# A change to a kernel

A Trainium2 kernel in Tile. Each change is traced through the code before it is run; then its result is given, and at the end why.

## The inputs

From the reference program:

~~~python
D_MODEL = 1024
BATCH = 1
SEQ = 1024
DEPTH = 2
DEC_BATCH = 8
DEC_SEQ = 8
PAST_LEN = 8192
PAGE_SIZE = 128
N_MIXERS = 2
N_HGRN = (DEPTH + 1) // 2
N_RWKV = DEPTH // 2
MIX_W = D_MODEL
HG_HEADS = 8
HG_DK = MIX_W // HG_HEADS
HG_DV = MIX_W // HG_HEADS
HG_CHUNK = 64
RW_N = 64
RW_HEADS = MIX_W // RW_N
RW_DECAY_LORA = 64
RW_ICL_LORA = 64
RW_VRES_LORA = 32
RW_LNX_EPS = 64e-5
MEM_LEN = 256
X_HEADS = 4
X_DH = 128
CROSS_W = X_HEADS * X_DH
BRANCH_W = MIX_W + CROSS_W
IN_COLS = 3 * MIX_W + CROSS_W + BRANCH_W
NORM_EPS = 1e-6
LOG_FLOOR = 1e-30
kernel_name = 'hgrn2_rwkv7_memxattn_decode_step'
F32 = jnp.float32
_first_inputs = setup_inputs
_narrow_inputs = setup_inputs
~~~

The reference program's inputs, by name, type and shape:

~~~text
x_prompt: float32 [1, 1024, 1024]
x_sample: float32 [8, 8, 1024]
mem_prompt: float32 [1, 256, 1024]
state_hgrn: float32 [1, 8, 8, 128, 128]
state_rwkv: float32 [1, 8, 16, 64, 64]
state_shift: float32 [1, 8, 1024]
cache_mem_k: float32 [2, 8, 256, 4, 128]
cache_mem_v: float32 [2, 8, 256, 4, 128]
norm_g: float32 [2, 1024]
w_in: float32 [2, 1024, 5120]
w_out: float32 [2, 1536, 1024]
mem_norm_g: float32 [2, 1024]
w_mem_kv: float32 [2, 1024, 1024]
hg_lb: float32 [1, 1024]
hg_onorm_g: float32 [1, 128]
rw_mu: float32 [1, 5, 1024]
rw_w0: float32 [1, 1024]
rw_w1: float32 [1, 1024, 64]
rw_w2: float32 [1, 64, 1024]
rw_a0: float32 [1, 1024]
rw_a1: float32 [1, 1024, 64]
rw_a2: float32 [1, 64, 1024]
rw_v0: float32 [0, 1024]
rw_v1: float32 [0, 1024, 32]
rw_v2: float32 [0, 32, 1024]
rw_kk: float32 [1, 1024]
rw_ka: float32 [1, 1024]
rw_rk: float32 [1, 16, 64]
rw_lnx_g: float32 [1, 1024]
rw_lnx_b: float32 [1, 1024]
final_g: float32 [1024]
~~~

## The kernel

This version passes the check below. Parts that the changes do not touch are left out, as marked.

~~~python
import math
from contextlib import ExitStack
import concourse.bass as bass
import concourse.tile as tile
from concourse import mybir
from concourse.masks import make_identity
from concourse._compat import with_exitstack
F32 = mybir.dt.float32
F32R = mybir.dt.float32r
I32 = mybir.dt.int32
AF = mybir.ActivationFunctionType
ALU = mybir.AluOpType
AX = mybir.AxisListType
PSUM = bass.MemoryType.PSUM
# ... lines 15 to 20 left out
T = TP + TS
KT = D // 128
NTT = 9
PCS = [(0, 384), (384, 384), (768, 320)]
# ... lines 25 to 36 left out
PLAN, PLAN2 = [[(x[0], int(x[1:])) for x in l.split()] for l in (
# ... lines 38 to 40 left out
ENG = dict(wm="gpsimd", um="gpsimd", vb="gpsimd", om="gpsimd", oa="gpsimd", bk0="gpsimd", bk1="vector", arA="gpsimd", arR="gpsimd", bx="vector", de="vector", ys="gpsimd", yr="vector", arC="gpsimd", sm="gpsimd", sa="vector", snm="vector", sna="vector", bkt="scalar", xm="scalar", ye="scalar")
# ... lines 42 to 69 left out
def setup(ctx, tc, g):
# ... lines 71 to 76 left out
    def open_psum(ng=3):
        g.psr.close()
        g.psg = g.psr.enter_context(tc.tile_pool(name="psg", bufs=ng, space=PSUM, reuse_waits="tile"))
        g.psm = g.psr.enter_context(tc.tile_pool(name="psm", bufs=8 - ng, space=PSUM, reuse_waits="tile"))
    g.open_psum = open_psum
    open_psum()
    g.sm = ctx.enter_context(tc.tile_pool(name="sm", bufs=6))
    c = g.cst
    g.ident = c.tile([128, 128], F32, name="ident")
    make_identity(nc, g.ident)
    g.mixT = g.dram.tile([BW, T], F32, name="mixT")
    g.brT = g.dram.tile([BW, T], F32, name="brT")
    g.x1 = g.dram.tile([T, D], F32, name="x1")
    g.vtk = g.dram.tile([T, D], F32, name="vtk0")
    g.kv1 = [g.dram.tile([128, XH, MEM], F32, name=f"kv1{j}") for j in range(2)]
    es = ExitStack()
    vp = es.enter_context(tc.tile_pool(name="vrp", bufs=1))
    vr = vp.tile([128, 128], F32, name="vrows")
    srcs = [g.norm_g.rearrange("a (k p) -> (a k) p", p=128),
            g.mem_norm_g.rearrange("a (k p) -> (a k) p", p=128),
            g.rw_mu.rearrange("o a (k p) -> (o a k) p", p=128),
            g.rw_w0.rearrange("a (k p) -> (a k) p", p=128),
            g.rw_a0.rearrange("a (k p) -> (a k) p", p=128),
            g.rw_kk.rearrange("a (k p) -> (a k) p", p=128),
            g.rw_ka.rearrange("a (k p) -> (a k) p", p=128),
            g.rw_rk.rearrange("a (k h) p -> (a k) (h p)", h=2),
            g.rw_lnx_g.rearrange("a (k p) -> (a k) p", p=128),
            g.rw_lnx_b.rearrange("a (k p) -> (a k) p", p=128)]
    names = ["ng", "mg", "mu", "w0", "a0", "kk", "ka", "rk", "lg", "lb"]
    r = 0
    g.vo = {}
    for nm, s in zip(names, srcs):
        n = s.shape[0]
        nc.sync.dma_start(out=vr[r:r + n, :], in_=s)
        g.vo[nm] = r
        r += n
    pv = g.psm.tile([128, 512], F32, name="pv", tag="m")
    nc.tensor.transpose(pv[:, :128], vr, g.ident)
    g.vec = c.tile([128, 128], F32, name="vec")
    nc.vector.tensor_copy(g.vec, pv[:, :128])
    sh = vp.tile([64, 128], F32, name="sh")
    nc.sync.dma_start(out=sh, in_=g.state_shift[0].rearrange("b (k p) -> (b k) p", p=128))
    pv = g.psm.tile([128, 64], F32, name="psh", tag="m")
    nc.tensor.transpose(pv, sh, g.ident[:64, :64])
    g.shT = c.tile([128, 64], F32, name="shT")
    nc.vector.tensor_copy(g.shT, pv)
    g.omu = c.tile([128, 48], F32, name="omu")
    nc.vector.tensor_scalar(g.omu, g.vec[:, g.vo["mu"]:g.vo["mu"] + 48], -1.0, 1.0, op0=ALU.mult, op1=ALU.add)
    es.close()
    g.onorm = c.tile([128, 1], F32, name="onorm")
    nc.gpsimd.dma_start(out=g.onorm, in_=g.hg_onorm_g.rearrange("a p -> p a"))
def pool(g, name, bufs, side="left"):
    return g.tc.tile_pool(name=name, bufs=bufs, side=side, reuse_waits="tile")
def sigmoid_ps(g, s, ps):
    nc = g.nc
    nc.vector.tensor_scalar(s, ps, -EXTOP, None, op0=ALU.max)
    nc.scalar.activation(s, s, AF.Exp, scale=-1.0)
    nc.scalar.activation(s, s, AF.Ln, bias=1.0)
    nc.scalar.activation(s, s, AF.Exp, scale=-1.0)
def vcol(g, nm, i):
    o = g.vo[nm] + i
    return g.vec[:, o:o + 1]
def rstd_of(g, ss, n, scale, eps, p=128, sm=None):
    nc = g.nc
    sm, w = (sm, 16) if sm else (g.sm, 9)
    v = sm.tile([128, w], F32, name="rv", tag="rv")
    nc.vector.tensor_scalar(v[:p, :n], ss, scale, eps, op0=ALU.mult, op1=ALU.add)
    y = sm.tile([128, w], F32, name="ry", tag="ry")
# ... lines 145 to 154 stand in the diff
    ss = g.sm.tile([128, 8], F32, name="ss", tag="ss")
    nc.scalar.activation(xs[:p], x[:p], AF.Square, accum_out=ss[:p, 0:1])
    r = rstd_of(g, ss[:p, 0:1], 1, 1.0 / D, EPS, p)
    nc.vector.tensor_scalar(xs[:p], x[:p], r, None, op0=ALU.mult)
def split(g, hi, lo, src, ehi="act", elo="pool"):
    nc = g.nc
    if ehi == "act":
        nc.scalar.activation(hi, src, AF.Copy)
    else:
        nc.vector.tensor_copy(hi, src)
    (nc.gpsimd if elo == "pool" else nc.vector).tensor_sub(lo, src, hi.bitcast(F32))
def load_w(g, pool, src, w, kt=KT, elo="pool", raws=2):
    nc = g.nc
    hi = pool.tile([128, kt, w], F32R, name="whi", tag="whi")
    lo = pool.tile([128, kt, w], F32R, name="wlo", tag="wlo")
    raw = pool.tile([128, kt, w], F32, name="wraw", tag="wraw", bufs=raws)
    nc.sync.dma_start(out=raw, in_=src.rearrange("(k p) c -> p k c", p=128))
    split(g, hi, lo, raw, elo=elo)
    return hi, lo
def mm3(g, out, ah, al, bh, bl, first, last):
    nc = g.nc
    nc.tensor.matmul(out, ah, bh, start=first, stop=False)
    nc.tensor.matmul(out, ah, bl, start=False, stop=False)
    nc.tensor.matmul(out, al, bh, start=False, stop=last)
def gemm_cm(g, w, xh, xl, pieces, evac, m=128, c0=0):
    wh, wl = w
    nk = wh.shape[1]
    for t0, n in pieces:
        ps = g.psg.tile([128, 512], F32, name="pg", tag="g")
        for k in range(nk):
            mm3(g, ps[:m, :n], wh[:, k, c0:c0 + m], wl[:, k, c0:c0 + m],
                xh(k)[:, t0:t0 + n], xl(k)[:, t0:t0 + n], k == 0, k == nk - 1)
        evac(ps[:m, :n], t0, n)
def gemm_ko(g, w, xh, xl, evac):
    nc = g.nc
    wh, wl = w
    nk = wh.shape[1]
    ps = [g.psg.tile([128, 512], F32, name="pg", tag="g") for _ in PCS]
    for k in range(nk):
        for a, x, first, last in ((wh, xh, k == 0, False), (wh, xl, False, False), (wl, xh, False, k == nk - 1)):
            for z, (t0, n) in zip(ps, PCS):
                nc.tensor.matmul(z[:, :n], a[:, k], x(k)[:, t0:t0 + n], start=first, stop=last)
    for z, (t0, n) in zip(ps, PCS):
        evac(z[:, :n], t0, n)
def build_hT(g, xsrc, layer, hi, lo, sp):
    nc = g.nc
    gb = g.vec[:, g.vo["ng"] + layer * KT:g.vo["ng"] + (layer + 1) * KT]
    for i in range(NTT):
        p = rows(i)
        x = sp.tile([128, D], F32, name="xin", tag="xin", bufs=4)
        nc.sync.dma_start(out=x[:p], in_=xsrc(i))
        xs = sp.tile([128, D], F32, name="xs", tag="xs", bufs=2)
        norm_rows(g, xs, x, p)
        h = sp.tile([128, KT, 128], F32, name="hf", tag="hf", bufs=2)
        for b in range(2):
            ps = g.psm.tile([128, 4, 128], F32, name="pt", tag="m")
            for j in range(4):
                k = 4 * b + j
                nc.tensor.transpose(ps[:, j, :p], xs[:p, 128 * k:128 * k + 128], g.ident[:p, :p])
            nc.vector.tensor_tensor(h[:, 4 * b:4 * b + 4, :p], ps[:, :, :p],
                                    gb[:, 4 * b:4 * b + 4, None].to_broadcast([128, 4, p]), op=ALU.mult)
        sl = (slice(None), slice(None), slice(128 * i, 128 * i + p))
        split(g, hi[sl], lo[sl], h[:, :, :p], elo="dve")
def memory_kv(g, mp, sp, kT0, v0):
    nc = g.nc
    xs = [sp("mxs")[:, :D] for _ in range(2)]
# ... lines 221 to 224 left out
    for layer in range(2):
# ... lines 226 to 228 left out
        for i in range(2):
            h = sp("mx")[:, :D].rearrange("p (k t) -> p k t", t=128)
            for b in range(2):
                ps = g.psm.tile([128, 4, 128], F32, name="pt", tag="m")
# ... lines 233 to 235 left out
                nc.vector.tensor_tensor(h[:, 4 * b:4 * b + 4], ps, gb[:, 4 * b:4 * b + 4, None].to_broadcast([128, 4, 128]),
                                        op=ALU.mult)
            sl = (slice(None), slice(None), slice(128 * i, 128 * i + 128))
            split(g, mh[sl], ml[sl], h)
# ... lines 240 to 251 left out
        for src, dst, out in ((kT, ko, g.o_ck), (vT, v, g.o_cv)):
            for i in range(2):
                ps = g.psm.tile([128, 4, 128], F32, name="pt", tag="m")
# ... lines 255 to 261 left out
def softmax_rows(g, pool, ps, nblk, layer, rowmask=None):
# ... lines 263 to 266 left out
    nm = g.sm.tile([128, 2], F32, name="nm", tag="nm")
    nc.vector.tensor_scalar(nm[:, :nblk], mx[:, :nblk], -QS, None, op0=ALU.mult)
    sm = g.sm.tile([128, 2], F32, name="smx", tag="smx")
    for b in range(nblk):
        nc.scalar.activation(P[:, b, :], ps[:, b, :], AF.Exp, bias=nm[:, b:b + 1], scale=QS,
                             accum_out=sm[:, b:b + 1])
    ri = g.sm.tile([128, 2], F32, name="ri", tag="ri")
    nc.vector.reciprocal(ri[:, :nblk], sm[:, :nblk])
    if rowmask is not None:
        nc.vector.tensor_mul(ri[:, :nblk], ri[:, :nblk], rowmask)
    for b in range(nblk):
        nc.vector.tensor_scalar(P[:, b, :], P[:, b, :], ri[:, b:b + 1], None, op0=ALU.mult)
# ... lines 279 to 281 left out
    ps = g.psx.tile([128, 2, MEM], F32, name="pxs", tag="x")
# ... lines 283 to 295 left out
class Cross:
    def __init__(self, g, layer, xh, xl, xk, xc, kT=None, v=None):
        self.g, self.layer, self.xh, self.xl, self.xk, self.xc = g, layer, xh, xl, xk, xc
        place = lambda t, nm: (t or xk.tile([128, 1024], F32, name=nm))[:, :1024]
# ... lines 300 to 315 left out
    def sample(self, bs, sp):
        g, nc, pool, layer = self.g, self.g.nc, self.xc, self.layer
        grp, bb, n = bs[0] // 4, bs[0] % 4, len(bs)
        ts = slice(32 * grp, 32 * grp + 32)
        ps = g.psx.tile([128, n, MEM], F32, name="pss", tag="x")
        vcs = []
        for x, b in enumerate(bs):
# ... lines 323 to 359 left out
def hgrn_masks(g, c):
    nc = g.nc
    si = c.tile([128, 32], I32, name="si")
    ti = c.tile([128, 32], I32, name="ti")
    xi = c.tile([128, 32], I32, name="xi")
    nc.gpsimd.iota(si, pattern=[[0, 32]], base=0, channel_multiplier=1)
    nc.gpsimd.iota(ti, pattern=[[1, 32]], base=0, channel_multiplier=0)
    nc.vector.tensor_scalar(si, si, 31, None, op0=ALU.bitwise_and)
# ... lines 368 to 373 left out
    base = c.tile([128, 32], F32, name="mbase")
    nc.vector.tensor_mul(base, a, u)
    lev = c.tile([128, 4, 32], I32, name="mlev")
    for n, h in enumerate((2, 4, 8, 16)):
# ... lines 378 to 381 left out
    return base, lev
def batch_masks(g):
    nc, c = g.nc, g.cst
    with pool(g, "bmt", 1) as tmp:
        pi, bi, t = (tmp.tile([128, 8], I32, name=nm) for nm in ("pi", "bi", "pq"))
        nc.gpsimd.iota(pi, pattern=[[0, 8]], base=0, channel_multiplier=1)
        nc.gpsimd.iota(bi, pattern=[[1, 8]], base=0, channel_multiplier=0)
        nc.vector.tensor_scalar(t, pi, 63, 3, op0=ALU.bitwise_and, op1=ALU.logical_shift_right)
        g.blk = c.tile([128, 8], F32, name="blk")
        nc.vector.tensor_tensor(g.blk, t, bi, op=ALU.is_equal)
        nc.vector.tensor_scalar(t, pi, 31, 3, op0=ALU.bitwise_and, op1=ALU.logical_shift_right)
        g.bmask = c.tile([128, 8], F32, name="bmask")
        nc.vector.tensor_tensor(g.bmask, t, bi, op=ALU.is_equal)
def hgrn_layer(ctx, g):
# ... lines 396 to 421 left out
    with pool(g, "xk", 1, "right") as xk:
        cr = Cross(g, 0, xh, xl, xk, None)
        with pool(g, "mem", 2, "right") as mp, pool(g, "ms", 8, "right") as ms:
            memory_kv(g, mp, lambda nm: slot(ms, nm), cr.kT, cr.v)
# ... lines 426 to 429 left out
        with pool(g, "hm", 1, "right") as hm, pool(g, "h2", 1, "right") as h2, pool(g, "xc", 1, "right") as xc, \
                pool(g, "hq", 1, "right") as hq, pool(g, "hs", BF["hs"], "right") as hs:
            cr.xc = xc
            hslot = lambda nm, b=0: hs.tile([128, 1024], F32, name=nm, tag="s")
# ... lines 434 to 438 left out
            def gate(j, ms):
# ... lines 440 to 444 left out
                def ev(ps, t0, n):
                    m, c = ms[t0 // 512], slice(t0 % 512, t0 % 512 + n)
# ... lines 447 to 489 left out
def slot(pool, nm):
    return pool.tile([128, T], F32, name=nm, tag="s")
def hgrn_head(g, hd, wp, xh, xl, h2, hq, mbase, mlev, att, atts, oT):
    nc = g.nc
    own = lambda nm, tag: hq.tile([128, HW[1]], F32, name=nm, tag=tag, bufs=BF[tag])
# ... lines 495 to 510 left out
    def ev_f(ps, t0, n):
        a, s = t0 // 512, slice(t0 % 512, t0 % 512 + n)
# ... lines 513 to 517 left out
        nc.vector.tensor_scalar(z, ps, -1.0, CAP, op0=ALU.mult, op1=ALU.min)
        nc.scalar.activation(l, l, AF.Exp, scale=-1.0)
        nc.scalar.activation(l, l, AF.Ln, bias=1.0)
# ... lines 521 to 525 left out
def hgrn_half(g, hd, half, h2, own, mbase, mlev, qk, zn, lt, vv, att, atts, oT, S):
    nc = g.nc
    N, nt = HW[half], 4
    mt = lambda nm, *shape, p=128: h2.tile([p, *shape], F32, name=nm, tag=nm, bufs=BF[nm])
    q, k, zn, lt = qk[:, :N], qk[:, QW:QW + N], zn[:, :N], lt[:, :N]
    f = own("f", "lt")[:, :N]
    nc.scalar.activation(f, lt, AF.Exp, scale=-1.0)
    kb = own("kb", "kb")[:, :N]
    nc.scalar.activation(kb[:, 1::2], zn[:, 1::2], AF.Exp)
    nc.vector.tensor_sub(zn, zn, lt)
    nc.scalar.activation(kb[:, 0::2], zn[:, 0::2], AF.Exp)
    nc.vector.tensor_mul(q[:, 1::2], q[:, 1::2], f[:, 1::2])
    nc.scalar.activation(k[:, 1::2], zn[:, 1::2], AF.Exp)
    cmp = mt("cmp", 5, 32)
    def diag_mms(lh, rh, sample):
        ps = g.ph["l"].tile([128, 5, 32], F32, name="plev", tag="m")
        for c in range(5 if sample else 4):
            for qd in range(4 if c < 4 else 2):
                o = 128 * c + 32 * qd
                nc.tensor.matmul(ps[32 * qd:32 * qd + 32, c, :], lh[:, o:o + 32], rh[:, o:o + 32],
                                 start=True, stop=True)
        return ps
    ps = diag_mms(kb, q, half)
    nc.vector.tensor_tensor(cmp[:, :4], ps[:, :4], mbase[:, None, :].to_broadcast([128, 4, 32]), op=ALU.mult)
    if half:
        nc.vector.tensor_tensor(cmp[:64, 4], ps[:64, 4], mbase[:64], op=ALU.mult)
# ... lines 552 to 558 left out
    nc.vector.tensor_tensor(two(q), two(q), two(f)[:, :, 0:1].to_broadcast([128, N // 2, 2]), op=ALU.mult)
    nc.vector.tensor_mul(k[:, 0::2], kb[:, 0::2], f[:, 1::2])
    def grow(h):
        n = N if h < LS else 512
        d, e = dec[h][:, :n // h], dec[2 * h][:, :n // (2 * h)]
        if h > 1:
# ... lines 565 to 567 left out
            nc.vector.tensor_tensor(v, v, w[:, :, :, None].to_broadcast([128, 2, n // (2 * h), h]), op=ALU.mult)
        nc.vector.tensor_mul(e, d[:, 0::2], d[:, 1::2])
    grow(1)
    for n, h in enumerate((2, 4, 8, 16)):
        ps = diag_mms(k, q, half and h < 8)
        nc.vector.copy_predicated(cmp[:, :4], mlev[:, n:n + 1, :].to_broadcast([128, 4, 32]), ps[:, :4])
# ... lines 574 to 576 left out
    for qd in range(4):
        s = slice(32 * qd, 32 * qd + 32)
# ... lines 579 to 581 left out
    ps = g.ph["l"].tile([128, 4, 32], F32, name="plev", tag="m")
# ... lines 583 to 587 left out
    for qd in (0, 2):
        s = slice(32 * qd, 32 * qd + 32)
        nc.scalar.activation(att[s, :, 32 * qd + 32:32 * qd + 64], ps[s], AF.Copy)
    grow(32)
    ps = g.ph["l"].tile([64, 4, 64], F32, name="plev", tag="m")
# ... lines 593 to 607 left out
    for c in range(4):
# ... lines 609 to 611 left out
        else:
            nc.vector.scalar_tensor_tensor(Sn, Ss[-1], eb[:, c:c + 1], pd[:, c, :], op0=ALU.mult, op1=ALU.add)
# ... lines 614 to 643 left out
    for j, s0 in enumerate(S0):
        vx = mt("vx", 4, 128, p=64)
        nc.vector.tensor_tensor(vx, vv[:64, 4:5].to_broadcast([64, 4, 128]),
                                g.blk[:64, 4 * j:4 * j + 4, None].to_broadcast([64, 4, 128]), op=ALU.mult)
        nc.vector.tensor_tensor(s0, s0, ebs[:, 4 * j:4 * j + 4, None].to_broadcast([128, 4, 128]), op=ALU.mult)
# ... lines 649 to 652 left out
def hgrn_norm_out(g, h2, po, n, p, dst):
    nc = g.nc
    sq = h2.tile([128, 4, 128], F32, name="sq", tag="sq", bufs=1)
    nc.scalar.activation(sq[:p, :n], po[:p, :n], AF.Square)
    ss = g.sm.tile([128, 8], F32, name="ss", tag="ss")
    nc.vector.tensor_reduce(ss[:p, :n], sq[:p, :n], axis=AX.X, op=ALU.add)
    r = rstd_of(g, ss[:p, :n], n, 1.0 / 128, EPS, p)
    on = h2.tile([128, 4, 128], F32, name="on", tag="on", bufs=1)
    nc.vector.tensor_tensor(on[:p, :n], po[:p, :n], r[:, :, None].to_broadcast([p, n, 128]), op=ALU.mult)
# ... lines 662 to 664 left out
    nc.scalar.activation(dst, pt.rearrange("p a b -> p (a b)"), AF.Copy, scale=g.onorm)
class NextNorm:
# ... lines 667 to 673 left out
    def __call__(self, i, p, x, xs):
# ... lines 675 to 677 left out
        for b in range(2):
            ps = g.psm.tile([128, 4, 128], F32, name="pt", tag="m")
# ... lines 680 to 683 left out
            if i < 8:
                nc.vector.tensor_tensor(Hp[:, 4 * b:4 * b + 4, 1 + 128 * i:129 + 128 * i], ps,
                                        gk.to_broadcast([128, 4, 128]), op=ALU.mult)
            else:
                for j in range(4):
                    nc.vector.tensor_scalar(Hs[:, 4 * b + j, :, 1:], ps[:, j, :64].rearrange("p (b s) -> p b s", s=LS),
                                            gb[:, 4 * b + j:4 * b + j + 1], None, op0=ALU.mult)
    def last_rows(self, tmp):
# ... lines 692 to 696 left out
        ps = g.psm.tile([128, 128], F32, name="pl", tag="m")
# ... lines 698 to 701 left out
def load_out_w(g, layer, pl, raws, ks):
    nc = g.nc
    out = {}
    for n, k in enumerate(ks):
# ... lines 706 to 710 left out
        split(g, hi, lo, raw, elo="dve" if k % 3 or layer == 0 and ODVE else "pool")
        out[k] = (hi, lo)
    return out
class BranchTile:
# ... lines 715 to 718 left out
    def load(self, ks):
        g, nc, pl, p = self.g, self.g.nc, self.pl, rows(self.i)
        ts = slice(128 * self.i, 128 * self.i + p)
        rd = lambda t, c: t.rearrange("(k c) t -> c k t", c=128)[:, c, ts]
        for k0 in ks[::4]:
            c = slice(k0, k0 + 4)
# ... lines 725 to 730 left out
            split(g, self.hi[:, c, :p], self.lo[:, c, :p], br[:, :, :p], elo="dve")
def out_proj(g, layer, ws, orp, orb, done, first=None, xp=None):
    nc, tc = g.nc, g.tc
    late = None
    for n, i in enumerate(SEQ):
        p = rows(i)
        ts = slice(128 * i, 128 * i + p)
# ... lines 738 to 747 left out
            src = g.x1[ts, :]
        nc.sync.dma_start(out=x[:p], in_=src)
        ps = [g.psm.tile([128, 512], F32, name="pout", tag="m") for _ in range(2)]
        for k in KS:
            wh, wl = ws[k]
            for a, w, first, last in ((bh, wh, k == KS[0], False), (bh, wl, False, False), (bl, wh, False, k == KS[-1])):
                for c in range(2):
                    nc.tensor.matmul(ps[c][:p], a[:, k, :p], w[:, 512 * c:512 * c + 512], start=first, stop=last)
        for c in range(2):
            nc.vector.tensor_add(x[:p, 512 * c:512 * c + 512], x[:p, 512 * c:512 * c + 512], ps[c][:p])
        xs = lambda: orp.tile([128, D], F32, name="xs", tag="xs", bufs=1)
        if layer == 0:
            nc.sync.dma_start(out=g.x1[ts, :], in_=x[:p])
            if late:
                done(*late, xs())
            late = (i, p, x)
        else:
            done(i, p, x, xs())
    return late
KAP = math.exp(-0.5)
def rwkv_masks(g, rc, c):
    nc = g.nc
    BF16 = mybir.dt.bfloat16
    si = c.tile([128, 64], I32, name="rsi")
    ti = c.tile([128, 64], I32, name="rti")
    xi = c.tile([128, 64], I32, name="rxi")
    nc.gpsimd.iota(si, pattern=[[0, 64]], base=0, channel_multiplier=1)
    nc.gpsimd.iota(ti, pattern=[[1, 64]], base=0, channel_multiplier=0)
    nc.vector.tensor_scalar(si, si, 63, None, op0=ALU.bitwise_and)
    nc.vector.tensor_tensor(xi, si, ti, op=ALU.bitwise_xor)
    m = g.rmask = rc.tile([128, 2, 128], F32, name="rm")
    for e in range(2):
        nc.vector.tensor_tensor(m[:, e, 64 - 64 * e:128 - 64 * e], ti, si, op=ALU.is_gt)
        nc.vector.tensor_tensor(m[:, e, 64 * e:64 * e + 64], ti, si, op=ALU.is_ge)
    b = c.tile([128, 64], F32, name="rb")
    nc.vector.tensor_scalar(b, xi, LS, None, op0=ALU.is_lt)
    g.rmask_s = rc.tile([128, 128], F32, name="rms")
    nc.vector.tensor_tensor(g.rmask_s.rearrange("p (a t) -> p a t", a=2), m[:, 0].rearrange("p (a t) -> p a t", a=2),
                            b[:, None, :].to_broadcast([128, 2, 64]), op=ALU.mult)
    g.smask = rc.tile([128, 512], BF16, name="smask")
    nc.vector.memset(g.smask, 1.0)
    nc.vector.memset(g.smask[:, 0:512:64], 0.0)
    g.smask_s = rc.tile([128, 256], BF16, name="smask_s")
    nc.vector.memset(g.smask_s, 1.0)
    nc.vector.memset(g.smask_s[:, 0:256:LS], 0.0)
    g.BKz = [rc.tile([128, 2, 4, 4, 64], F32, name=f"BKz{k}") for k in range(2)]
    for k in range(2):
        for h in range(2):
            nc.gpsimd.memset(g.BKz[k][HV[1 - h], h], 0.0)
    g.Xc = rc.tile([128, 16, 16], F32, name="Xc")
    nc.vector.memset(g.Xc, 0.0)
    nc.vector.memset(g.Xc.rearrange("p r t -> p (r t)")[:, 0:256:17], 1.0)
    g.N1p = rc.tile([128, 16, 32], F32, name="N1p")
    for q in range(4):
        s = slice(32 * q, 32 * q + 32)
        nc.vector.tensor_copy(g.N1p[s], g.ident[s, None, s].to_broadcast([32, 16, 32]))
    g.m16 = rc.tile([128, 32], I32, name="m16")
    nc.gpsimd.iota(g.m16, pattern=[[0, 32]], base=0, channel_multiplier=1)
    nc.vector.tensor_scalar(g.m16, g.m16, 16, 4, op0=ALU.bitwise_and, op1=ALU.logical_shift_right)
    g.bm = rc.tile([128, 2], F32, name="bm")
    nc.vector.tensor_copy(g.bm[:, 1:2], g.m16[:, 0:1])
    nc.vector.tensor_scalar(g.bm[:, 0:1], g.bm[:, 1:2], -1.0, 1.0, op0=ALU.mult, op1=ALU.add)
    nc.vector.memset(g.m16[:, 16:], 0)
def key_consts(g, rc, sp):
    nc = g.nc
    ob = rc.tile([128, 2], F32, name="ob")
# ... lines 814 to 821 stand in the diff
    nc.vector.tensor_scalar(g.omka, g.vec[:, g.vo["ka"]:g.vo["ka"] + KT], -1.0, 1.0, op0=ALU.mult, op1=ALU.add)
    g.rkb = sp.tile([128, KT, 2], F32, name="rkb")
    nc.vector.tensor_tensor(g.rkb, ob[:, None, :].to_broadcast([128, KT, 2]),
                            g.vec[:, g.vo["rk"]:g.vo["rk"] + KT, None].to_broadcast([128, KT, 2]), op=ALU.mult)
def rwkv_layer(ctx, g, nn, left):
    nc, tc = g.nc, g.tc
    dr = g.dram
    g.sgw = dr.tile([D, T], F32, name="sgw")
    g.agT = dr.tile([D, T], F32, name="agT")
    g.kkT = dr.tile([D, T], F32, name="kkT")
    g.bbT = dr.tile([D, T], F32, name="bbT")
    g.k2T = dr.tile([D, T], F32, name="k2T")
    g.rTr = dr.tile([D, T], F32, name="rTr")
    g.vtk = dr.tile([T, D], F32, name="vtk")
    g.gT = dr.tile([BW, T], F32, name="gT")
    wp = g.wp
    Hp, Hs = nn.Hp, nn.Hs
    es = ExitStack()
    sp = ctx.enter_context(pool(g, "spare", 1, "right"))
    g.bs = sp.tile([128, 9, 16], F32, name="bs")
    rp = es.enter_context(pool(g, "ring", 1, "right"))
    ev = es.enter_context(pool(g, "ev", EV, "right"))
    mxs = ExitStack()
    kc = mxs.enter_context(pool(g, "kc", 1, "right"))
    mx = mxs.enter_context(pool(g, "mx", 2, "right"))
    omu = g.omu
    zb = kc.tile([128, 512], mybir.dt.bfloat16, name="zb0")
    nc.vector.memset(zb, 0.0)
    g.open_psum(6)
    def evslot(nm="evs"):
        return slot(ev, nm)
    g.mixes = 1
    def rslot(t, i, dt=F32R):
        return (sp if 4 <= i < 7 else rp).tile([128, T], dt, name=t, tag=f"{t}{i}")
    def mix(m, pieces=((0, T),)):
        hs, ls = zip(*[[rslot(t, (8 * g.mixes + k) % 11) for t in ("xhi", "xlo")] for k in range(KT)])
        g.mixes += 1
        x = (lambda k: hs[k]), (lambda k: ls[k])
        if m is not None:
            for t0, n in pieces:
                blend(m, hs, ls, t0, n)
        return x
    def parts(k, t0, n):
        t1 = min(t0 + n, TP)
        yield slice(t0, t1), Hp[:, k, 1 + t0:1 + t1], Hp[:, k, t0:t1], lambda t: t
        if t0 + n == T:
            yield slice(TP, T), Hs[:, k, :, 1:], Hs[:, k, :, :LS], lambda t: t.rearrange("p (b s) -> p b s", s=LS)
    def own(x, t0, n, dve=False):
        for k in range(KT):
            for c, h, _, f in parts(k, t0, n):
                split(g, f(x[0](k)[:, c]), f(x[1](k)[:, c]), h, elo="dve" if dve or k % 2 else "pool")
    def blend(m, hs, ls, t0, n):
        for k in range(KT):
            x = mx.tile([128, T], F32, name="xm", tag="xm")
            for c, h, hq, f in parts(k, t0, n):
                if k % 2:
                    nc.scalar.activation(f(x[:, c]), h, AF.Identity, scale=omu[:, m * KT + k:m * KT + k + 1])
                else:
                    nc.vector.tensor_scalar(f(x[:, c]), h, omu[:, m * KT + k:m * KT + k + 1], None, op0=ALU.mult)
                nc.vector.scalar_tensor_tensor(f(x[:, c]), hq, vcol(g, "mu", m * KT + k), f(x[:, c]), op0=ALU.mult, op1=ALU.add)
            c = slice(t0, t0 + n)
            split(g, hs[k][:, c], ls[k][:, c], x[:, c], elo="dve" if k % 2 else "pool")
    tc.keep_in_program_order(nc.scalar.preload_act_table_set("sigmoid_and_others"))
    with pool(g, "lora", LB, "right") as lp:
        def hilo(nm, src):
            h = wp.tile([128, D], F32R, name=nm + "h", tag="whi")
            l = wp.tile([128, D], F32R, name=nm + "l", tag="wlo")
            split(g, h, l, src, elo="dve")
# ... lines 890 to 895 left out
        for nm, v in (("l1a", omu), ("l1b", muv)):
            sc = wp.tile([128, KT, 2, 64], F32, name="l1s", tag="wraw", bufs=2)
            for z, m in enumerate((1, 4)):
                nc.vector.tensor_tensor(sc[:, :, z], raw[:, :, z], v[:, m * KT:m * KT + KT, None].to_broadcast([128, KT, 64]), op=ALU.mult)
            l1.append(hilo(nm, sc.rearrange("p k z c -> p (k z c)")))
        xh, xl = mix(None)
        ph, pl = ev.tile([128, T], F32R, name="ph", tag="s")[:, :1024].rearrange("p (a k t) -> a p k t", a=2, t=TS)
        for k in range(KT):
            f = lambda t: t[:, k].rearrange("p (b s) -> p b s", s=LS)
            split(g, f(ph), f(pl), Hs[:, k, :, :LS], elo="dve")
        t1 = evslot("t1")
        th = lp.tile([128, T], F32R, name="th", tag="th")
        tl = lp.tile([128, T], F32R, name="tl", tag="tl")
        nx = evslot("nx")
        nc.vector.memset(nx[:, 0:1], 0.0)
        for t0, n in PCS:
# ... lines 912 to 917 left out
            for z, (wh, wl) in enumerate(l1):
                o, w = (pq, m) if z else (ps, n)
                for k in range(KT):
                    ks, x = slice(128 * k, 128 * k + 128), slice(t0, t0 + w)
                    for i, (a, v) in enumerate(((wh, xh), (wh, xl), (wl, xh))):
                        nc.tensor.matmul(o[:, :w], a[:, ks], v(k)[:, x], start=k + i == 0,
                                         stop=(k, i) == (KT - 1, 2) and (z == 1 or not smp))
            for k in range(KT if smp else 0):
                wh, wl = l1[1]
                ks = slice(128 * k, 128 * k + 128)
                for i, (a, v) in enumerate(((wh, ph), (wh, pl), (wl, ph))):
                    nc.tensor.matmul(ps[:, m:n], a[:, ks], v[:, k], start=False, stop=(k, i) == (KT - 1, 2))
            c = slice(t0, t0 + n)
# ... lines 931 to 935 left out
            split(g, th[:, c], tl[:, c], t1[:, c], elo="dve")
        def outer(src, rs, ro, bias, dst):
# ... lines 938 to 941 left out
            for j in range(8):
                cs = slice(128 * j, 128 * j + 128)
                o = evslot()
                for t0, n in PCS:
                    ps = g.psg.tile([128, 512], F32, name="pg", tag="g")
                    mm3(g, ps[:, :n], l2h[:, cs], l2l[:, cs], th[:, t0:t0 + n], tl[:, t0:t0 + n], True, True)
                    nc.scalar.activation(o[:, t0:t0 + n], ps[:, :n], AF.Sigmoid, bias=vcol(g, bias, j))
# ... lines 949 to 954 left out
    kp = kps.enter_context(pool(g, "kp", 2, "right"))
    key_consts(g, kc, sp)
    tc.keep_in_program_order(nc.scalar.preload_act_table_set("natural_log_exp_and_others"))
    def proj(col0, cols, xh, xl, dst, fn, after=None, gemm=gemm_ko, raws=2):
        late = None
        for j in cols:
# ... lines 961 to 969 left out
            gemm(g, w, xh, xl, *((PCS,) if gemm is gemm_cm else ()), evac)
# ... lines 971 to 977 left out
    proj(D, range(8), xh, xl, None, None, lambda j, o: key_direction(g, kp, j, o, evslot))
    xh, xl = mix(3)
    for c in range(4):
        ws = [load_w(g, wp, g.w_in[1, 512 * q:512 * q + 512, 2048 + 256 * c:2048 + 256 * c + 256], 256, kt=4) for q in range(2)]
        ps = [g.psg.tile([128, 2, 256], F32, name="pg", tag="g") for _ in range(5)]
        for j, z in enumerate(ps):
            p = 128 if j < 4 else 64
            nc.tensor.matmul(z[:p].rearrange("p a c -> p (a c)"), zb[:, :p], zb, start=True, stop=False)
        for k in range(KT):
            wh, wl = ws[k // 4]
            for i in range(NTT):
                p = rows(i)
                z, xi = ps[i // 2][:p, i % 2], slice(128 * i, 128 * i + p)
# ... lines 991 to 994 left out
        for j, z in enumerate(ps):
# ... lines 996 to 1010 left out
    pool_ps = lambda nm, n, st=g.psr, side="left": st.enter_context(
        tc.tile_pool(name=nm, bufs=n, space=PSUM, side=side, reuse_waits="tile"))
    psx = ExitStack()
    g.psm, g.psg, g.psx = pool_ps("psscore", 2, side="right"), pool_ps("psg", 3), pool_ps("psx", 3, psx)
# ... lines 1015 to 1020 left out
    seq = [Blk(g, i, P, n) for n, i in enumerate(RSEQ)]
# ... lines 1022 to 1029 left out
    with pool(g, "xk", 1) as xk, pool(g, "xc", 1) as xc:
# ... lines 1031 to 1033 left out
        fill = lambda nm, b: evslot(nm) if nm == "kcT" else spare[nm == "vc"][1 + b % 2]
# ... lines 1035 to 1053 left out
    with pool(g, "rl", 1, "right") as rl, pool(g, "sm2", 2, "right") as g.sm2:
# ... lines 1055 to 1063 left out
        g.zb = rl.tile([128, 128], mybir.dt.bfloat16, name="zb")
        nc.vector.memset(g.zb, 0.0)
        g.chain = [g.psg.tile([128, 4, 128], F32, name=f"chain{j}", tag="g") for j in range(2)]
        g.chainS = g.psg.tile([128, 4, 128], F32, name="chainS", tag="g")
        nc.vector.memset(g.chainS, 0.0)
        p1 = ExitStack()
        P["1"] = p1.enter_context(pool(g, "r1", 1, "right"))
        ops(0, "values")
        ops(1, "score", "tokens", "inverse")
        ops(2, "pre")
        pairs = list(range(8))
        for n, x in enumerate(seq):
            if n == SIN:
                smp.sample_in()
            with tc.high_priority():
                x.chain()
            ops(n + 1, "values")
            weave(seq[n + 1].merge_steps() if n + 1 < len(seq) else (), seq[n + 2].score_steps() if n + 2 < len(seq) else (), *WV)
            ops(n + 2, "tokens", "inverse")
            ops(n + 3, "pre")
            if n:
                seq[n - 1].out()
            if n > seq.index(smp) and pairs:
                smp.sample_out(pairs[:SOUT])
                pairs = pairs[SOUT:]
            if n == len(seq) - 2:
                pS.close()
                g.wp = ctx.enter_context(pool(g, "wp2", 2))
                owa, orb = ctx.enter_context(pool(g, "owA", 1)), ctx.enter_context(pool(g, "orb1", 1))
                first = BranchTile(g, 1, orb, SEQ[0])
                first.load(KS)
                ws = load_out_w(g, 1, owa, [(g.wp, {})], KS[:OWB])
        with tc.high_priority():
            seq[-1].out(True)
        p1.close()
        seq[-1].final_state()
        g.open_psum()
        with pool(g, "owB", 1, "right") as owb, pool(g, "orp", 2, "right") as orp, pool(g, "orb2", 1, "right") as ore:
            fg = owb.tile([128, D], F32, name="fg")
            nc.sync.dma_start(out=fg, in_=g.final_g.rearrange("(a d) -> a d", a=1).broadcast_to([128, D]))
            ws |= load_out_w(g, 1, owb, [(g.wp, {})], KS[OWB:])
            def final(i, p, x, xs):
                norm_rows(g, xs, x, p)
                nc.gpsimd.tensor_mul(xs[:p], xs[:p], fg[:p])
                dst = g.o_yp[0, 128 * i:128 * i + 128, :] if i < 8 else g.o_ys.rearrange("b s d -> (b s) d")
                nc.sync.dma_start(out=dst, in_=xs[:p])
            out_proj(g, 1, ws, orp, [orb, ore], final, first)
def copy(nc, eng, dst, src):
    if eng == "scalar":
        nc.scalar.activation(dst, src, AF.Copy)
    else:
        getattr(nc, eng).tensor_copy(dst, src)
def weave(a, b, na, nb):
    its, n = [iter(a), iter(b)], (na, nb)
    while its[0] or its[1]:
        for x in range(2):
            for _ in range(n[x]):
                if its[x] and next(its[x], 0) == 0:
                    its[x] = None
def key_direction(g, kp, pr, k, slot_):
    nc = g.nc
    cr = slice(128 * pr, 128 * pr + 128)
    kkw = vcol(g, "kk", pr)
    ag = slot_("ag")
    nc.sync.dma_start(out=ag, in_=g.agT[cr, :])
    k2 = slot_("k2")
# ... lines 1130 to 1153 stand in the diff
def bonus(g, pr, r, slot_):
    nc = g.nc
    k2 = slot_("k2")
    nc.sync.dma_start(out=k2, in_=g.k2T[128 * pr:128 * pr + 128, :])
    nc.vector.tensor_mul(k2, k2, r)
    pb = g.psm.tile([128, 9, 2], F32, name="pb", tag="m")
    for i in range(NTT):
        p = rows(i)
        nc.tensor.matmul(pb[:p, i, :], k2[:, 128 * i:128 * i + p], g.rkb[:, pr, :], start=True, stop=True)
    for r in ((slice(0, 128),), HV)[pr // 4]:
        nc.vector.tensor_copy(g.bs[HV[r == HV[0]] if pr >= 4 else r, :8, 2 * pr:2 * pr + 2], pb[r, :8])
    nc.vector.tensor_copy(g.bs[:64, 8, 2 * pr:2 * pr + 2], pb[:64, 8])
class Blk:
    def __init__(self, g, i, pools, at):
        self.g, self.pools, self.at = g, pools, at
        self.sample = i == 8
        self.E, self.t0, self.n, self.i = (1 if i == 8 else 2), 128 * i, rows(i), i
        self.prev = None
    def tile(self, nm, tag, *shape, p=128):
        return self.pools[WHERE.get(tag, "1")].tile([p, *shape], F32, name=nm, tag=tag, bufs=RB1.get(tag, 1))
    def spare(self, nm, tag, n):
        return self.pools["a"].tile([128, T], F32, name=nm, tag=tag)[:, :n]
    def slot(self, nm):
        return self.tile(nm, "s", 512)[:, :4 * self.n]
    def pre(self):
        self.AR, self.ec = [], []
        for k in range(2):
            self.pre_group(k)
    def pre_group(self, k):
        g = self.g
        nc = g.nc
        def ld(src, nm):
            t = self.slot(nm)
            nc.sync.dma_start(out=t.rearrange("p (c t) -> p c t", c=4),
                              in_=src[512 * k:512 * k + 512, self.t0:self.t0 + self.n].rearrange("(c p) t -> p c t", p=128))
            return t
        sg = ld(g.sgw, "sg")
        kk = ld(g.kkT, "kk")
        bb = ld(g.bbT, "bb")
        k2 = ld(g.k2T, "k2")
        a = self.at % 3
        AR = self.spare("AR", f"{('xhi', 'xlo')[k]}{4 + a}", 1024)
        AR = AR.rearrange("p (c e t) -> p c e t", c=4, t=64)
        self.AR.append(AR)
        BK = g.BKz[k]
        G = self.slot("G")
        nc.vector.tensor_tensor_scan(G, g.smask_s if self.sample else g.smask, sg, 0.0, op0=ALU.mult, op1=ALU.add)
        En, E1 = sg, G
        nc.scalar.activation(En, G, AF.Exp, scale=KAP)
        nc.scalar.activation(E1, G, AF.Exp, scale=-KAP)
        v4 = lambda t: t.rearrange("p (c e t) -> p c e t", c=4, t=64)
        ai, ri = (slice(1, 2), slice(0, 1)) if self.sample else (slice(1, 3), slice(0, 4, 3))[::1 - 2 * k]
        for h in range(2):
            getattr(nc, ENG["bk0"]).tensor_mul(BK[HV[h], h, :, ri, :], v4(k2)[HV[h]], v4(En)[HV[h]])
        r = ld(g.rTr, "r")
        for h in range(2):
            getattr(nc, ENG["bk1"]).tensor_mul(BK[HV[h], h, :, ai, :], v4(bb)[HV[h]], v4(En)[HV[h]])
        c = LS if self.sample else 64
        cut = lambda t: t.rearrange("p (c x s) -> p c x s", c=4, s=c)
        A = AR[:, :, 1, :].rearrange("p c (x s) -> p c x s", s=c) if self.sample else AR[:, :, ai, :]
        getattr(nc, ENG["arA"]).tensor_mul(A[:, :, :, 1:], cut(kk)[:, :, :, 1:], cut(E1)[:, :, :, :c - 1])
        getattr(nc, ENG["arC"]).tensor_copy(A[:, :, :, 0:1], cut(kk)[:, :, :, 0:1])
        getattr(nc, ENG["arR"]).tensor_mul(AR[:, :, ri, :], v4(r), v4(E1))
        ec = self.tile("ec", "ecs" if self.sample else "ec", 4, 8 if self.sample else 2)
        nc.scalar.activation(ec, cut(E1)[:, :, :, c - 1], AF.Copy)
        self.ec.append(ec)
# ... lines 1220 to 1225 left out
    def score_steps(self):
# ... lines 1227 to 1230 left out
        for k in range(2):
# ... lines 1232 to 1234 left out
            for e in range(E):
                for h in range(2):
                    ps = g.psm.tile([128, 4, 128], F32, name="psc", tag="m")
# ... lines 1238 to 1241 left out
                    nc.vector.tensor_tensor(Q[:, e, h], ps, m[:, None].to_broadcast([128, 4, 128]), op=ALU.mult)
# ... lines 1243 to 1246 left out
    def tokens(self):
# ... lines 1248 to 1251 left out
        for k in range(2):
# ... lines 1253 to 1258 left out
            for h in range(2):
                ps = g.psm.tile([128, E, 4, 64], F32, name="pbk", tag="m")
# ... lines 1261 to 1276 left out
    def inverse(self):
        g, E, Q = self.g, self.E, self.Q
        nc = g.nc
        quart = [(e, q, slice(64 * (1 - e) + 32 * q, 64 * (1 - e) + 32 * q + 32)) for e in range(E) for q in range(2)]
        al = slice(64, 128) if self.sample else slice(0, 128)
        na = 64 if self.sample else 128
        un = lambda k, e, s, c: Q[k][s, self.turn(e, k), :, :, c].rearrange("p h c t -> p (h c) t")
        ac = lambda e, o, n: slice(self.acol(e, 0).start + o, self.acol(e, 0).start + o + n)
        self.quart, self.un, self.ac = quart, un, ac
        Ld = self.tile("Ld", "Ld", 16, 32)
        for k in range(2):
            for e, q, s in quart:
                for b in range(2):
                    o = 16 * b + 8 * k
                    nc.scalar.activation(Ld[s, :, o:o + 8].rearrange("p t u -> p u t"), un(k, e, s, ac(e, 32 * q + 16 * b, 16)),
                                         AF.Copy, scale=g.bm[s, b:b + 1])
# ... lines 1293 to 1298 left out
        for t in range(1, 16):
            nc.vector.tensor_tensor(pd[al, :t, :t], Xc[al, :t, :t], L16[al, t:t + 1, :t].to_broadcast([na, t, t]), op=ALU.mult)
            nc.vector.tensor_reduce(Xc[al, :t, t], pd[al, :t, :t], axis=AX.X, op=ALU.add)
        XI = self.tile("XI", "Ld", 16, 2, 16)
        for b in range(2):
            nc.scalar.activation(XI[al, :, b], Xc[al], AF.Copy, scale=g.bm[al, b:b + 1])
# ... lines 1305 to 1309 left out
    def merge_steps(self):
# ... lines 1311 to 1315 left out
        tl = lambda nm: g.psi.tile([128, 16, 32], F32, name=nm, tag="i")
        def prods(nm, qs, out, lhs, rhs, evac):
            for k in range(0, len(qs), 2):
                zs = [(c, tl(nm)) for c in qs[k:k + 2]]
# ... lines 1320 to 1331 left out
        up = lambda s: slice(s.start + 32, s.stop + 32)
        prods("pn1", order, same, lambda u, e, q, s: Qu(u, e, s, 32 * q), lambda u, e, q, s: XN[s, u],
              lambda z, e, q, s: nc.vector.copy_predicated(N1[s], g.m16[s, None, :].to_broadcast([32, 16, 32]), z))
# ... lines 1335 to 1353 left out
        ps = g.psn.tile([128, NB, 64], F32, name="ps0", tag="n")
# ... lines 1355 to 1375 left out
    def chain(self):
# ... lines 1377 to 1381 left out
        for e in range(E):
# ... lines 1383 to 1388 left out
            def start(k):
                G = Gs[k]
                if not self.sample and not S:
                    nc.tensor.matmul(G, g.zb, g.zb[:, None, :].to_broadcast([128, 4, 128]), start=True, stop=False)
# ... lines 1393 to 1443 left out
            for k in range(2):
                pS = g.chainS
                if not self.sample:
# ... lines 1447 to 1451 left out
                    ecb = self.ec[k][:, :, e:e + 1].to_broadcast([128, 4, 128])
                    if S:
                        nc.vector.tensor_add(Sk, pS, S[k])
                        getattr(nc, ENG["sm"]).tensor_tensor(Sk, Sk, ecb, op=ALU.mult)
                    else:
                        nc.vector.tensor_tensor(Sk, pS, ecb, op=ALU.mult)
# ... lines 1458 to 1469 left out
    def final_state(self):
        g = self.g
        nc = g.nc
        for k in range(2):
            pf = g.psm.tile([128, 4, 128], F32, name="pf", tag="m")
# ... lines 1475 to 1481 left out
    def sample_out(self, pairs):
        g = self.g
        nc = g.nc
        for p in pairs:
# ... lines 1486 to 1491 left out
            for h in range(2):
                getattr(nc, ENG["bx"]).tensor_mul(bx[:, h], self.BKt[k][:, 0, j:j + 1, HV[h]].to_broadcast([128, NB, 64]),
                                     g.blk[:, :, None].to_broadcast([128, NB, 64]))
# ... lines 1495 to 1497 left out
            getattr(nc, ENG["de"]).tensor_mul(de, g.id2[:, None, :].to_broadcast([128, NB, 64]),
                                 self.ec[k][:, j, :, None].to_broadcast([128, NB, 64]))
# ... lines 1500 to 1506 left out
    def out_group(self, k, last):
        g, yv, n = self.g, self.yv[k], self.n
        nc = g.nc
        mul, add = [getattr(nc, "vector" if last else ENG[x]) for x in ("om", "oa")]
        heads = lambda t: t.rearrange("p c (h i) -> p (c h) i", h=2)
        free = {"vv": "xlo4 xlo5", "sqt": "xhi5 xhi6", "oT": "xlo6 xhi4"}
        o4 = lambda nm: (self.spare(nm, free[nm].split()[k], 512).rearrange("p (c i) -> p c i", c=4) if last
                         else self.tile(nm, "o4", 4, 128))
        vv = o4("vv")
        halves = [(self.rcol(e, k), slice(self.t0 + 64 * e, self.t0 + 64 * e + 64)) for e in range(self.E)]
        if self.turn(0, k) == 0:
            halves = [(slice(0, n), slice(self.t0, self.t0 + n))]
# ... lines 1519 to 1521 left out
        (nc.vector if last else getattr(nc, ENG["vb"])).tensor_mul(v, v, g.bs[:n, self.i, 8 * k:8 * k + 8, None].to_broadcast([n, 8, 64]))
        y = heads(yv[:n])
        mu = g.sm2.tile([128, 8], F32, name="gmu", tag="gmu")[:n]
        nc.vector.tensor_reduce(mu, y, axis=AX.X, op=ALU.add)
        nc.vector.tensor_scalar(mu, mu, 1.0 / 64, None, op0=ALU.mult)
        (nc.vector if last else getattr(nc, ENG["ys"])).tensor_tensor(y, y, mu[:, :, None].to_broadcast([n, 8, 64]), op=ALU.subtract)
        sqt = heads(o4("sqt")[:n])
        nc.scalar.activation(sqt, y, AF.Square)
        vs = g.sm2.tile([128, 8], F32, name="gvs", tag="gvs")[:n]
        nc.vector.tensor_reduce(vs, sqt, axis=AX.X, op=ALU.add)
        rs = rstd_of(g, vs, 8, 1.0 / 64, 64e-5, n, g.sm2)
        (nc.vector if last else getattr(nc, ENG["yr"])).tensor_tensor(y, y, rs[:, :, None].to_broadcast([n, 8, 64]), op=ALU.mult)
        mul.tensor_mul(yv[:n], yv[:n], g.lg[:n, 4 * k:4 * k + 4])
        add.tensor_add(yv[:n], yv[:n], vv[:n])
# ... lines 1536 to 1539 left out
        for j in range(4):
            for r, ts in halves:
                nc.scalar.activation(oT[:, j, ts.start - self.t0:ts.stop - self.t0], pt[:, j, r], AF.Identity,
                                     bias=vcol(g, "lb", 4 * k + j))
        nc.scalar.dma_start(out=g.mixT[512 * k:512 * k + 512, self.t0:self.t0 + n].rearrange("(c p) t -> p c t", p=128),
                            in_=oT[:, :, :n])
HV = (slice(0, 64), slice(64, 128))
# ... lines 1547 to 1563 left out
def kernel(**inputs):
# ... lines 1565 to 1575 left out
    for i, (_, shape) in enumerate(OUTS):
# ... lines 1577 to 1581 left out
~~~

## The check

Each version is built for the chip and then run in the instruction-level simulator with its race detector on. The run must end, and the outputs must be finite and agree with the reference within bounds. A version can fail by a data race, a semaphore race, a deadlock, NaN or inf, wrong values, a read of memory that it has not written, or a refusal by the build. The simulator fills memory that was never written with NaN and refuses most reads of bytes that still belong to an earlier tile. Tile gives a tile its slot at its first write; tiles of one tag take their slots in the order in which the code first writes them, while other ready work may be reordered; a deadlock over slots is found when the kernel is built.

## Change 1, to the kernel above

~~~diff
--- before.py
+++ after.py
@@ -145,10 +145,9 @@
     nc.scalar.activation(y[:p, :n], v[:p, :n], AF.Ln)
     nc.scalar.activation(y[:p, :n], y[:p, :n], AF.Exp, scale=-0.5)
     t = sm.tile([128, w], F32, name="rt", tag="rt")
-    nc.vector.tensor_mul(t[:p, :n], y[:p, :n], y[:p, :n])
-    nc.vector.tensor_mul(t[:p, :n], t[:p, :n], v[:p, :n])
-    nc.vector.tensor_scalar(t[:p, :n], t[:p, :n], -0.5, 1.5, op0=ALU.mult, op1=ALU.add)
-    nc.vector.tensor_mul(y[:p, :n], y[:p, :n], t[:p, :n])
+    nc.vector.tensor_mul(t[:p, :n], y[:p, :n], v[:p, :n])
+    nc.vector.scalar_tensor_tensor(t[:p, :n], t[:p, :n], -0.5, y[:p, :n], op0=ALU.mult, op1=ALU.mult)
+    nc.vector.scalar_tensor_tensor(y[:p, :n], t[:p, :n], 1.5, y[:p, :n], op0=ALU.add, op1=ALU.mult)
     return y[:p, :n]
 def norm_rows(g, xs, x, p):
     nc = g.nc
@@ -814,8 +813,16 @@
     nc.vector.memset(ob, 0.0)
     nc.vector.memset(ob[:64, 0:1], 1.0)
     nc.vector.memset(ob[64:, 1:2], 1.0)
-    g.oblk = rc.tile([128, 128], F32R, name="oblk")
-    nc.vector.tensor_copy(g.oblk.rearrange("p (h c) -> p h c", h=2), ob[:, :, None].to_broadcast([128, 2, 64]))
+    g.osel = rc.tile([128, 32], F32, name="osel")
+    nc.vector.tensor_copy(g.osel.rearrange("p (h c) -> p h c", h=2), ob[:, :, None].to_broadcast([128, 2, 16]))
+    g.bsel = rc.tile([128, 128], F32, name="bsel")
+    ri, ci = (rc.tile([128, 2], I32, name=nm) for nm in ("bri", "bci"))
+    nc.gpsimd.iota(ri, pattern=[[0, 2]], base=0, channel_multiplier=1)
+    nc.gpsimd.iota(ci, pattern=[[1, 2]], base=0, channel_multiplier=0)
+    nc.vector.tensor_scalar(ri, ri, 16, 4, op0=ALU.bitwise_and, op1=ALU.logical_shift_right)
+    rh = rc.tile([128, 2], F32, name="brh")
+    nc.vector.tensor_tensor(rh, ri, ci, op=ALU.is_equal)
+    nc.vector.tensor_scalar(g.bsel.rearrange("p (h c) -> p h c", h=2), rh[:, :, None].to_broadcast([128, 2, 64]), 1.0 / 16, None, op0=ALU.mult)
     g.c8 = rc.tile([128, 1], F32, name="c8")
     nc.vector.memset(g.c8, 8.0 * math.log(2.0))
     g.omka = rc.tile([128, KT], F32, name="omka")
@@ -1130,24 +1137,26 @@
     nc.scalar.activation(k2, ag, AF.Identity, scale=vcol(g, "ka", pr), bias=g.omka[:, pr:pr + 1])
     nc.gpsimd.tensor_mul(k2, k2, k)
     nc.sync.dma_start(out=g.k2T[cr, :], in_=k2)
-    for t0, n in PCS:
-        c = slice(t0, t0 + n)
-        tl = lambda nm, dt=F32: kp.tile([128, 384], dt, name=nm, tag=nm)[:, :n]
-        sh, sl, n2, rn = tl("sh", F32R), tl("sl", F32R), tl("n2"), tl("rn")
-        sq = n2
-        nc.scalar.activation(sq, k[:, c], AF.Square, scale=kkw)
-        split(g, sh, sl, sq)
-        ps = g.psm.tile([128, 512], F32, name="pn", tag="m")[:, :n]
-        nc.tensor.matmul(ps, g.oblk, sh, start=True, stop=False)
-        nc.tensor.matmul(ps, g.oblk, sl, start=False, stop=True)
-        nc.vector.tensor_scalar(n2, ps, 1e-24, None, op0=ALU.max)
-        nc.scalar.activation(rn, n2, AF.Ln, scale=2.0 ** 16)
-        nc.scalar.activation(rn, rn, AF.Exp, scale=-0.5, bias=g.c8)
-        nc.vector.tensor_mul(n2, n2, rn)
-        nc.vector.tensor_mul(n2, n2, rn)
-        nc.vector.tensor_scalar(n2, n2, -0.5, 1.5, op0=ALU.mult, op1=ALU.add)
-        nc.vector.tensor_mul(rn, rn, n2)
-        nc.vector.scalar_tensor_tensor(k[:, c], k[:, c], kkw, rn, op0=ALU.mult, op1=ALU.mult)
+    tl = lambda nm: kp.tile([128, 384], F32, name=nm, tag=nm)
+    n2, rn = tl("n2"), tl("rn")
+    ps = g.psm.tile([96, 384], F32, name="pn", tag="m")
+    for i, (t0, n) in enumerate(PCS):
+        sq = tl("sq")
+        nc.scalar.activation(sq[:, :n], k[:, t0:t0 + n], AF.Square, scale=kkw)
+        nc.tensor.matmul(ps[32 * i:32 * i + 32, :n], g.osel, sq[:, :n], start=True, stop=True)
+    r, n = slice(0, 96), PCS[2][1]
+    nc.vector.tensor_scalar(n2[r, :n], ps[:, :n], 1e-24, None, op0=ALU.max)
+    nc.vector.tensor_scalar(n2[:64, n:], ps[:64, n:], 1e-24, None, op0=ALU.max)
+    nc.scalar.activation(rn[r], n2[r], AF.Ln, scale=2.0 ** 16)
+    nc.scalar.activation(rn[r], rn[r], AF.Exp, scale=-0.5, bias=g.c8[r])
+    nc.vector.tensor_mul(n2[r], n2[r], rn[r])
+    nc.vector.scalar_tensor_tensor(n2[r], n2[r], -0.5, rn[r], op0=ALU.mult, op1=ALU.mult)
+    nc.vector.scalar_tensor_tensor(rn[r], n2[r], 1.5, rn[r], op0=ALU.add, op1=ALU.mult)
+    for i, (t0, n) in enumerate(PCS):
+        c, q = slice(t0, t0 + n), slice(32 * i, 32 * i + 32)
+        ps = g.psm.tile([128, 384], F32, name="pr", tag="m")[:, :n]
+        nc.tensor.matmul(ps, g.bsel[q], rn[q, :n], start=True, stop=True)
+        nc.vector.scalar_tensor_tensor(k[:, c], k[:, c], kkw, ps, op0=ALU.mult, op1=ALU.mult)
         nc.vector.scalar_tensor_tensor(ag[:, c], ag[:, c], -1.0, k[:, c], op0=ALU.mult, op1=ALU.mult)
     nc.sync.dma_start(out=g.kkT[cr, :], in_=k)
     nc.sync.dma_start(out=g.bbT[cr, :], in_=ag)
~~~

### Trace

1. The diff, hunk by hunk.
 - `rstd_of`: four VectorE ops on tags "rv", "ry" and "rt" become one `tensor_mul` and two `scalar_tensor_tensor`. Buffers and shapes are the same.
 - `key_consts`: `g.oblk` [128,128] F32R goes. Added in `rc` are `g.osel` [128,32], `g.bsel` [128,128], `bri` and `bci` [128,2] I32, and `brh` [128,2].
 - `key_direction`, first half: per-piece tiles "sh", "sl", "n2" and "rn" become one `n2` and one `rn` of [128,384] per call, plus "sq" per piece. One PSUM tile `pn` [96,384] receives three products at partitions 0, 32 and 64.
 - `key_direction`, middle: the clamp runs as two `tensor_scalar` lines, and Ln, Exp and the Newton step run once on slices of `n2` and `rn` with `r = slice(0, 96)`.
 - `key_direction`, end: per piece a `pr` PSUM tile, a K=32 matmul from `g.bsel[q]` and `rn[q, :n]`, then the products into `k` and `ag`.

2. `rstd_of` arithmetic. Old: y·(1.5 − 0.5·y²·v). New: t = y·v; t = (t·−0.5)·y = −0.5·y²·v; y = (t + 1.5)·y. These are equal up to rounding. `v`, `y` and `t` start at partition 0 in SBUF, so both inputs of each op share a quadrant. In-place outputs use the same pattern as their input. Tile tracks the read-after-write on `t` and `y`. Each tag is still allocated once per call, in the same order.

3. Do the selectors have the right values? `ob` is 1 in column 0 for partitions 0–63 and 1 in column 1 for 64–127. `g.osel` repeats each column 16 times, so output row m of the product is head 0's sum for m<16 and head 1's sum for 16≤m<32. In `g.bsel`, `ri` = (p & 16) >> 4, and `ci` is 0 or 1 by column. `rh[p, h]` is 1 where they match, and it is spread over 64 columns with factor 1/16. For quadrant 1, partitions 32–47 give bit 0 and 48–63 give bit 1, in step with `pn` rows 32–47 and 48–63. The last product sums 16 equal rows times 1/16 and returns the head's value. Every byte of `osel`, `bsel`, `ri`, `ci` and `rh` has a writer before its use.

4. The `pn` matmuls. Shapes: lhsT `g.osel` is [128,32], rhs `sq[:, :n]` is [128,n], out is [32,n].
 - i=0: rows 0–31, columns 0–383.
 - i=1: rows 32–63, columns 0–383.
 - i=2: rows 64–95, columns 0–319.
 Could one `start=True` spoil another region? The Trainium skill's PSUM page says the clear covers the bank times the quadrants written, and clears bits rather than data. Each output is one separate quadrant with a single matmul, so nothing is lost. A row is 384·4 = 1536 bytes, inside the 2048-byte bank. All three use all 128 contraction rows, so there are no differing row tiles in the bank. Both operands are F32, so no mixed-dtype pair arises.

5. Reads of `pn`. `ps[:, :n]` with n = `PCS[2][1]` = 320 reads 96 rows by 320 columns, all written by the three matmuls. `ps[:64, n:]` reads rows 0–63, columns 320–383, written by i=0 and i=1. The unwritten PSUM corner, rows 64–95 at columns 320–383, is not read.

6. What does `n2` hold afterwards? The first clamp writes `n2[r, :n]`: partitions 0–95, columns 0–319. The second writes `n2[:64, n:]`: partitions 0–63, columns 320–383. Left over: partitions 64–95, columns 320–383, which is 32 × 64 elements, 256 bytes per partition.

7. Who reads that corner? `nc.scalar.activation(rn[r], n2[r], AF.Ln, scale=2.0 ** 16)` slices partitions only, so the free dimension is all 384 columns of `tl`'s [128,384]. It covers partitions 64–95 at columns 320–383. Is there an earlier writer under this tile? `tl("n2")` is called fresh in each `key_direction` call, no memset follows, and the two `tensor_scalar` lines are its only writers before the Ln. No line closes the suspicion. On the first pair, pr=0, the slot holds either never-written bytes (NaN) or bytes of an earlier tile in that space, since the `lora` pool on the same side was used before. With `kp` at two buffers, the third call would meet the first call's `n2` as well, but the first call already faults.

8. Does the corner reach an output? Exp, the mul and both `scalar_tensor_tensor` lines work on `rn[r]` and `n2[r]` at full width, elementwise, so bad values stay in that corner. The last piece reads `rn[q, :n]` with q = 64–95 and n=320, leaving it out. The final numbers would therefore be clean. The offence is the Ln's read itself, which happens whatever its result is used for.

9. Remaining places. In the `pr` matmuls, lhsT `g.bsel[q]` [32,128] and rhs `rn[q, :n]` both start at partition 32i, for i=0, 1, 2, so the row groups match. Each output is its own `pr` tile, so different row tiles do not share a bank while their tiles are live. The earlier `pn` is released after its two clamps, before the `pr` tiles need slots, and each `pr` is released after its single read. With two "m" slots (`open_psum(6)` leaves 8−6 = 2), `pn` then `pr`, `pr`, `pr` forms no cycle.

10. The `scalar_tensor_tensor` that writes `k` has `k` in SBUF, the pointer scalar `kkw`, and `ps` as its one PSUM tensor, which VectorE may take. The result k·kkw·rn is as before, and the `ag` line is unchanged. `g.c8[r]` is a [96,1] bias matching 96 partitions. The Newton step gives (−0.5·n2·rn·rn + 1.5)·rn, the old value.

11. Space: `kp` goes from four tags to three of 384 fp32, so it shrinks. `kc` swaps 512 bytes for 128 + 512 plus three tiny tiles. That growth is small.

12. Weighing. Algebra, selector patterns, PSUM regions and operand rules hold. One fault stands, and it is certain on every schedule: the Ln over `n2[r]` reads 32 partitions × 64 columns that no instruction wrote. It comes in the first `key_direction` call. Had the corner been fresh memory, NaN would appear only in unused bytes, so the read itself is the first failure. The forecast is a refused read of unwritten or stale bytes.

Verdict before the run: it reads memory that it has not written, or goes out of bounds (chance of passing: 5 in 100).

### Result

The version read memory that it had not written, or went out of bounds.

~~~text
RuntimeError: Attempt to read data for sbuf tensor n2_12043 (id: 1211) accessed memory that's potentially conflicting with
  - th_11191 (line 914, id: 1137)
~~~

## Trying a fix

Step 7 found this fault: `n2_12043` (id 1211) is the `n2` that the Ln reads through `n2[r]`. The stale bytes belong to `th_11191` (id 1137, made at line 914), of the closed `lora` pool. A repair must write partitions 64 to 95, columns 320 to 383, before Ln.

~~~diff
--- before.py
+++ after.py
@@ -1146,4 +1146,5 @@
         nc.tensor.matmul(ps[32 * i:32 * i + 32, :n], g.osel, sq[:, :n], start=True, stop=True)
     r, n = slice(0, 96), PCS[2][1]
+    nc.vector.memset(n2[64:96, n:], 1.0)
     nc.vector.tensor_scalar(n2[r, :n], ps[:, :n], 1e-24, None, op0=ALU.max)
     nc.vector.tensor_scalar(n2[:64, n:], ps[:64, n:], 1e-24, None, op0=ALU.max)
~~~

The memset fills 32 partitions by 64 columns, and the two clamps fill the rest of `n2[r]`, so the Ln reads only written bytes. A value of 1.0 stays finite through Ln, Exp and Newton, and no `pr` product reads that corner. No tile or byte of space is added. A second fault could still hide in the quadrant matmuls or the two PSUM slots, but their shapes and order recount cleanly. Chance of passing: 88 in 100.

The patched version passed the check.

The run confirms that the Ln no longer meets unwritten bytes and that the outputs agree with the reference; the patched version was not run on a chip. The patch cures the fault by writing the corner, and keeps the whole change. It costs one more VectorE instruction in each `key_direction` call, for values that no output uses. The try's "must" was too strong: splitting the Ln and the later ops on `rn[r]` and `n2[r]` at column 320, as the two clamps are split, would also remove the read of the corner, though that was not run. No hunk was tested alone, so none is proven by itself.

## Why change 1 failed

The deciding rule is the check's: it refuses most reads of bytes still held by an earlier tile, an `activation` such as this Ln included, whatever becomes of the result. The replaced code sliced every scratch tile to `[:, :n]` through `tl`, so each op read exactly the columns that its piece had written.

On a chip (not run), the code confines the stale values: the later ops are elementwise, and the last matmul reads only `rn[q, :n]` with n = 320. Only the checker objects.

The trace in hindsight. The forecast was right. Step 7 decided it, from the corner counted in step 6, and both hold. Step 7 left open whether the bytes were never written or an earlier tile's; the message settles that they conflict with a tile of the "lora" pool the step had pointed to. The patched version keeps the `rstd_of` change, the selectors, the quadrant layout of `pn` and the `pr` loop, which supports steps 2, 3, 4 and 9 in the simulator; it settles nothing about the chip. No second fault showed.

To carry over. When per-piece work is packed into one tile and pieces differ in width, compare the exact rectangle written with the rectangle each later full-width op reads, even if the surplus never reaches an output.
